# RWKV mixing: the second tile's projections into chunk space are written to the opposite partition halves, and both tiles' matmuls are interleaved

A Trainium2 kernel in raw Bass, reviewed for correctness before it was run.

## The reference

~~~python
import math
import jax, jax.numpy as jnp
from jax import lax
import numpy as np
D_MODEL = 2048
BATCH = 1
SEQ = 256
DEPTH = 2
CHUNK = 64
N_MIXERS = 2
N_A = (DEPTH + 1) // 2
N_B = DEPTH // 2
RMS_EPS = 1e-6
A_HEAD = 64
A_HEADS = D_MODEL // A_HEAD
A_DECAY_LORA = max(32, int(round(1.8 * D_MODEL ** 0.5 / 32)) * 32)
A_AAA_LORA = max(32, int(round(1.8 * D_MODEL ** 0.5 / 32)) * 32)
A_MV_LORA = max(32, int(round(1.3 * D_MODEL ** 0.5 / 32)) * 32)
A_GATE_LORA = max(32, int(round(0.6 * D_MODEL ** 0.8 / 32)) * 32)
A_GN_EPS = A_HEAD * 1e-5
B_HEADS = 16
B_HEAD_DIM = 128
B_KV_RANK = 512
B_IDX_HEADS = 8
B_IDX_DIM = 128
TOPK_MAX = 256
Q_BLOCK = 128
B_Q_W = B_HEADS * B_HEAD_DIM
B_QI_W = B_IDX_HEADS * B_IDX_DIM
B_IN_W = B_Q_W + B_KV_RANK + B_QI_W + B_IDX_DIM + B_IDX_HEADS
B_SCALE = B_HEAD_DIM ** -0.5
B_IDX_W_SCALE = (B_IDX_HEADS ** -0.5) * (B_IDX_DIM ** -0.5)
D_FF = ((8 * D_MODEL // 3 + 255) // 256) * 256
kernel_name = 'hybrid_rwkv7_dsa_adaln_encoder'
def _rmsnorm(x):
    xf = x.astype(jnp.float32)
    return (xf * lax.rsqrt(jnp.mean(xf * xf, axis=-1, keepdims=True) + RMS_EPS)).astype(x.dtype)
def _modulate(x, shift, scale):
    return _rmsnorm(x) * (1 + scale[:, None, :]) + shift[:, None, :]
def _rwkv7_scan(r, w, k, v, kk, a):
    B, T, H, N = r.shape
    def step(S, inp):
        r_t, w_t, k_t, v_t, kk_t, a_t = inp
        sa = jnp.einsum('bhij,bhj->bhi', S, -kk_t)
        S = (S * w_t[:, :, None, :]
             + sa[..., None] * (kk_t * a_t)[:, :, None, :]
             + v_t[..., None] * k_t[:, :, None, :])
        y = jnp.einsum('bhij,bhj->bhi', S, r_t)
        return S, y
    xs = tuple(jnp.moveaxis(t, 1, 0) for t in (r, w, k, v, kk, a))
    S0 = jnp.zeros((B, H, N, N), jnp.float32)
    _, ys = lax.scan(step, S0, xs)
    return jnp.moveaxis(ys, 0, 1)
def _rwkv7_mixer(h, v_first, mu, w_rkv, w0, w1, w2, a0, a1, a2, g1, g2,
                 k_k, k_a, r_k, ln_w, ln_b, w_o, vres):
    B, T, D = h.shape
    f32 = jnp.float32
    h_prev = jnp.pad(h, ((0, 0), (1, 0), (0, 0)))[:, :T]
    dx = h_prev - h
    xr, xw, xk, xv, xa, xg = (h + dx * mu[i] for i in range(6))
    r = xr @ w_rkv[0]
    k = xk @ w_rkv[1]
    v = xv @ w_rkv[2]
    w_log = -jax.nn.softplus(-(w0 + jnp.tanh(xw @ w1) @ w2).astype(f32)) - 0.5
    decay = jnp.exp(-jnp.exp(w_log))
    if vres is None:
        v_first = v
    else:
        v0, v1, v2 = vres
        v = v + (v_first - v) * jax.nn.sigmoid(v0 + (xv @ v1) @ v2)
    a = jax.nn.sigmoid((a0 + (xa @ a1) @ a2).astype(f32))
    g = jax.nn.sigmoid(xg @ g1) @ g2
    def heads(t):
        return t.astype(f32).reshape(B, T, A_HEADS, A_HEAD)
    kk = heads(k * k_k)
    kk = kk / jnp.maximum(jnp.linalg.norm(kk, axis=-1, keepdims=True), 1e-12)
    k = k.astype(f32) * (1 + (a - 1) * k_a)
    r_h, k_h, v_h, w_h, a_h = heads(r), heads(k), heads(v), heads(decay), heads(a)
    y = _rwkv7_scan(r_h, w_h, k_h, v_h, kk, a_h)
    mean = jnp.mean(y, axis=-1, keepdims=True)
    var = jnp.mean(jnp.square(y - mean), axis=-1, keepdims=True)
    y = ((y - mean) * lax.rsqrt(var + A_GN_EPS)).reshape(B, T, D) * ln_w + ln_b
    bonus = jnp.sum(r_h * k_h * r_k, axis=-1, keepdims=True) * v_h
    y = (y + bonus.reshape(B, T, D)) * g
    return y.astype(h.dtype) @ w_o, v_first
def _dsa_mixer(h, w_in, kv_norm, kidx_norm, w_uk, w_uv, w_o):
    B, T, D = h.shape
    f32 = jnp.float32
    proj = h @ w_in
    q, c_kv, q_idx, k_idx, w_idx = jnp.split(
        proj, [B_Q_W, B_Q_W + B_KV_RANK, B_Q_W + B_KV_RANK + B_QI_W,
               B_Q_W + B_KV_RANK + B_QI_W + B_IDX_DIM], axis=-1)
    q = q.reshape(B, T, B_HEADS, B_HEAD_DIM)
    c_kv = _rmsnorm(c_kv) * kv_norm
    q_idx = q_idx.reshape(B, T, B_IDX_HEADS, B_IDX_DIM)
    k_idx = _rmsnorm(k_idx) * kidx_norm
    w_idx = w_idx * B_IDX_W_SCALE
    topk = min(TOPK_MAX, T // 4)
    nb = T // Q_BLOCK
    key_pos = jnp.arange(T, dtype=jnp.int32)
    q_pos = key_pos.reshape(nb, Q_BLOCK)
    def to_blocks(t):
        return jnp.moveaxis(t.reshape((B, nb, Q_BLOCK) + t.shape[2:]), 1, 0)
    def block(args):
        q_b, qi_b, wi_b, pos_b = args
        limit = (pos_b // CHUNK + 1) * CHUNK
        rel = jnp.maximum(jnp.einsum('bqhd,bsd->bqhs', qi_b, k_idx), 0)
        score = jnp.einsum('bqh,bqhs->bqs', wi_b, rel).astype(f32)
        admissible = key_pos[None, :] < limit[:, None]
        score = jnp.where(admissible[None], score, -jnp.inf)
        _, sel = lax.top_k(score, topk)
        valid = sel < limit[None, :, None]
        ckv_sel = jax.vmap(lambda kv, ix: kv[ix])(c_kv, sel)
        q_lat = jnp.einsum('bqhd,hdc->bqhc', q_b, w_uk)
        logits = jnp.einsum('bqhc,bqkc->bqhk', q_lat, ckv_sel).astype(f32) * B_SCALE
        logits = jnp.where(valid[:, :, None, :], logits, -jnp.inf)
        p = jax.nn.softmax(logits, axis=-1).astype(h.dtype)
        o_lat = jnp.einsum('bqhk,bqkc->bqhc', p, ckv_sel)
        o = jnp.einsum('bqhc,hcd->bqhd', o_lat, w_uv)
        return o.reshape(B, Q_BLOCK, B_Q_W)
    o = lax.map(block, (to_blocks(q), to_blocks(q_idx), to_blocks(w_idx), q_pos))
    o = jnp.moveaxis(o, 0, 1).reshape(B, T, B_Q_W)
    return o @ w_o
def _swiglu(h, w1, w3, w2):
    return (jax.nn.silu(h @ w1) * (h @ w3)) @ w2
def setup_inputs(seed: int = 0) -> dict:
    key = jax.random.key(seed)
    ks = iter(jax.random.split(key, 40))
    def nrm(shape, scale):
        return scale * jax.random.normal(next(ks), shape, jnp.float32)
    def unif(shape, lo, hi):
        return jax.random.uniform(next(ks), shape, jnp.float32, lo, hi)
    D = D_MODEL
    n_res = N_A - 1
    return {
        'x': nrm((BATCH, SEQ, D), 1.0),
        'c': nrm((BATCH, D), 1.0),
        'ada_w': nrm((DEPTH, D, 6 * D), D ** -0.5),
        'ada_b': nrm((DEPTH, 6 * D), 0.02),
        'a_mu': unif((N_A, 6, D), 0.0, 1.0),
        'a_w_rkv': nrm((N_A, 3, D, D), D ** -0.5),
        'a_w0': unif((N_A, D), -6.0, -1.0),
        'a_w1': nrm((N_A, D, A_DECAY_LORA), D ** -0.5),
        'a_w2': nrm((N_A, A_DECAY_LORA, D), 0.1 * A_DECAY_LORA ** -0.5),
        'a_a0': nrm((N_A, D), 0.1),
        'a_a1': nrm((N_A, D, A_AAA_LORA), D ** -0.5),
        'a_a2': nrm((N_A, A_AAA_LORA, D), 0.5 * A_AAA_LORA ** -0.5),
        'a_v0': nrm((n_res, D), 0.1),
        'a_v1': nrm((n_res, D, A_MV_LORA), D ** -0.5),
        'a_v2': nrm((n_res, A_MV_LORA, D), 0.5 * A_MV_LORA ** -0.5),
        'a_g1': nrm((N_A, D, A_GATE_LORA), D ** -0.5),
        'a_g2': nrm((N_A, A_GATE_LORA, D), A_GATE_LORA ** -0.5),
        'a_k_k': 0.85 + nrm((N_A, D), 0.05),
        'a_k_a': 1.0 + nrm((N_A, D), 0.05),
        'a_r_k': nrm((N_A, A_HEADS, A_HEAD), 0.1),
        'a_ln_w': 1.0 + nrm((N_A, D), 0.05),
        'a_ln_b': nrm((N_A, D), 0.02),
        'a_w_o': nrm((N_A, D, D), D ** -0.5),
        'b_w_in': nrm((N_B, D, B_IN_W), D ** -0.5),
        'b_kv_norm': 1.0 + nrm((N_B, B_KV_RANK), 0.05),
        'b_kidx_norm': 1.0 + nrm((N_B, B_IDX_DIM), 0.05),
        'b_w_uk': nrm((N_B, B_HEADS, B_HEAD_DIM, B_KV_RANK), B_KV_RANK ** -0.5),
        'b_w_uv': nrm((N_B, B_HEADS, B_KV_RANK, B_HEAD_DIM), B_KV_RANK ** -0.5),
        'b_w_o': nrm((N_B, B_Q_W, D), B_Q_W ** -0.5),
        'f_w1': nrm((DEPTH, D, D_FF), D ** -0.5),
        'f_w3': nrm((DEPTH, D, D_FF), D ** -0.5),
        'f_w2': nrm((DEPTH, D_FF, D), D_FF ** -0.5),
        'final_norm': 1.0 + nrm((D,), 0.05),
    }
def reference(x, c, ada_w, ada_b, a_mu, a_w_rkv, a_w0, a_w1, a_w2, a_a0, a_a1, a_a2,
              a_v0, a_v1, a_v2, a_g1, a_g2, a_k_k, a_k_a, a_r_k, a_ln_w, a_ln_b, a_w_o,
              b_w_in, b_kv_norm, b_kidx_norm, b_w_uk, b_w_uv, b_w_o,
              f_w1, f_w3, f_w2, final_norm):
    mod_all = jnp.einsum('bd,lde->lbe', jax.nn.silu(c), ada_w) + ada_b[:, None, :]
    v_first = None
    for i in range(DEPTH):
        shift1, scale1, gate1, shift2, scale2, gate2 = jnp.split(mod_all[i], 6, axis=-1)
        h = _modulate(x, shift1, scale1)
        j = i // N_MIXERS
        if i % N_MIXERS == 0:
            vres = None if j == 0 else (a_v0[j - 1], a_v1[j - 1], a_v2[j - 1])
            y, v_first = _rwkv7_mixer(h, v_first, a_mu[j], a_w_rkv[j], a_w0[j], a_w1[j], a_w2[j],
                                      a_a0[j], a_a1[j], a_a2[j], a_g1[j], a_g2[j],
                                      a_k_k[j], a_k_a[j], a_r_k[j], a_ln_w[j], a_ln_b[j],
                                      a_w_o[j], vres)
        else:
            y = _dsa_mixer(h, b_w_in[j], b_kv_norm[j], b_kidx_norm[j], b_w_uk[j], b_w_uv[j], b_w_o[j])
        x = x + gate1[:, None, :] * y
        h = _modulate(x, shift2, scale2)
        x = x + gate2[:, None, :] * _swiglu(h, f_w1[i], f_w3[i], f_w2[i])
    return _rmsnorm(x) * final_norm
_drawn_inputs = setup_inputs
def setup_inputs(seed=0):
    import zlib
    import numpy as np
    out = dict(_drawn_inputs(seed))
    spreads = {}
    factors = {'a_w1': 6.82, 'a_w2': 7.269, 'a_ln_b': 5.277, 'b_kv_norm': 3.98, 'b_kidx_norm': 3.303}
    for name, (base, spread) in spreads.items():
        noise = np.random.default_rng([zlib.crc32(name.encode()), seed]).standard_normal(out[name].shape)
        drawn = base * np.exp(spread * noise) if base else spread * noise
        out[name] = __import__('jax').numpy.asarray(drawn.astype(out[name].dtype))
    for name, factor in factors.items():
        out[name] = (out[name] * factor).astype(out[name].dtype)
    return out
~~~

## The kernel before

This version passed the check below.

Parts that the change does not touch are left out, as marked.

~~~python
from contextlib import ExitStack
import concourse.bass as bass
from concourse import mybir
P = 128
T = 256
D = 2048
KT = D // P
FF = 5632
FT = FF // P
HD = 64
C = 64
NC = T // C
COLS = 256
UK = 4
UNIT = UK * COLS
RAW, SPL = 8, 4
EARLY = 8
ADA_FIRST = 48
DEC = -0.6065306597126334
NEG = -3.0e38
TAKEN = -3.3e38
BAR = -1.0e30
TOPK = 64
HEADS, KVR, IH = 16, 512, 8
IDX_SCALE = (IH ** -0.5) * (128 ** -0.5)
ATT_SCALE = 128 ** -0.5
RMS_EPS = 1e-6
GN_EPS = HD * 1e-5
F32 = mybir.dt.float32
F32R = mybir.dt.float32r
ALU = mybir.AluOpType
ACT = mybir.ActivationFunctionType
AX = mybir.AxisListType.X
MUL, ADD, SUB, MAX = ALU.mult, ALU.add, ALU.subtract, ALU.max
PV_MU, PV_W0, PV_A0, PV_KK, PV_KA, PV_RK, PV_LNW, PV_LNB, PV_FN = 0, 96, 112, 128, 144, 160, 176, 192, 208
PV_ADA, PV_KVN, PV_KIN, PV_N = 224, 416, 420, 421
LINEAR_ARMED = ("group_taken0", "group_taken1", "hidden", "hid_lo")
ENTRY_ONLY = ("c_loaded", "c_sigmoid", "silu_made", "x_loaded0", "x_loaded1", "x_squared", "pv_loaded", "constants", "x_normed", "modulated", "made", "rest_taken", "first_used", "first_loaded0", "first_loaded1", "first_loaded2", "first_loaded3")
BESIDE_MIXING = ("ada_loaded0", "ada_loaded1", "ada_added", "mod_ready")
ARMED = frozenset(LINEAR_ARMED)
def one(name):
    return 1 if name in ARMED else 0
def chunks(ap):
    return ap.rearrange("p (c t) -> p c t", c=NC)
class Evac:
# ... lines 46 to 56 left out
    def small_out(self, act, i, g, used):
        p = self.p
        act.wait_ge(p.s("unit_used"), i * 8 + used)
        act.wait_ge(p.s(f"group_taken{g}"), i + (self.c0 + 1))
        p.nc.scalar.activation(self.small[:, g], p.ps[:, 2 * g:2 * g + 2, T:2 * T], ACT.Copy).then_inc(p.s(f"small_out{g}"), 1)
    def halves_added(self, dve, i, g, out):
        p = self.p
# ... lines 64 to 100 left out
class Mixed:
# ... lines 102 to 118 left out
    def mix(self, dve, k, c, out):
        p = self.p
        dve.wait_ge(p.s("mix_m1"), k + (self.m0 + 1))
        p.nc.vector.scalar_tensor_tensor(out, p.hpad[:, bass.ds(k, 1), 0:T], p.pv[:, bass.ds(k + (PV_MU + 16 * self.mu), 1)],
                                         p.m1[:, c % 2:c % 2 + 1, :], MUL, ADD).then_inc(p.s("mixed"), 1)
    def copy(self, act, k, c):
        p = self.p
        act.wait_ge(p.s("mixed"), k + (self.m0 + 1))
        p.nc.scalar.activation(self.hi[:, bass.ds(k, 1), :], p.mixf[:, c:c + 1, :], ACT.Copy).then_inc(p.s("act_hi"), 1)
    def first(self, dve, k):
        if k >= 4:
# ... lines 130 to 272 left out
class Glu(Evac):
# ... lines 274 to 277 left out
    def act(self, act, i, g, used):
# ... lines 279 to 284 left out
        else:
            act.wait_ge(s("hidden"), i + (self.c + 2))
            nc.scalar.activation(p.hid_hi[:, bass.ds(i * 2, 2), :], p.hf[:], ACT.Copy).then_inc(s("hid_hi"), 1)
    def dve(self, dve, i, g, used):
        p, nc, s = self.p, self.p.nc, self.p.s
# ... lines 290 to 326 left out
GROUPS_LAST = Order((0, 4, 1, 5, 2, 6, 3, 7))
class Linear:
# ... lines 329 to 514 left out
    def tensor(self, pe):
# ... lines 516 to 519 left out
        def ordered():
            for n, u in enumerate(self.order.units):
# ... lines 522 to 532 left out
                p.multiply(n, kt, kt * q, 4 * kt, COLS, ((0, P), (P, 2 * P)), self.act_src,
                           (2 * g, 2 * g + 1)).then_inc(s("unit_used"), 1)
        def body(i, starts=False, ends=False):
            for g in range(2):
                pe.wait_ge(s(f"group_taken{g}"), i + (self.c0 + 1))
                for q in range(self.begun if starts and g == 0 else 0, 4):
# ... lines 539 to 544 left out
                    p.multiply(u, kt, kt * q, 4 * kt, COLS, ((0, P), (P, 2 * P)), self.act_src,
                               (2 * g, 2 * g + 1), "tile_done" if ends and u == 7 else None).then_inc(s("unit_used"), 1)
        at = 0
        if self.order:
# ... lines 549 to 560 left out
class Loras:
# ... lines 562 to 565 left out
    def __init__(self, prog, following):
# ... lines 567 to 572 left out
        I = prog.i
# ... lines 574 to 600 left out
    def take(self, act, n):
# ... lines 602 to 605 left out
        if q == 2:
            nc.scalar.activation(self.out(q, t), o, ACT.Copy).then_inc(s("lora_taken"), 1)
            return
        for b in range(2):
# ... lines 610 to 612 left out
    def scalar(self, act):
# ... lines 614 to 620 left out
        act.wait_ge(s("lora_in"), 3)
        nc.scalar.activation(p.lhid[0:96, 1, :], ps[0:96, 5, 0:T], ACT.Copy).then_inc(s("lora_taken"), 1)
        act.wait_ge(s("ada_added"), p.rows_before_mixing)
        for n in range(self.taken_first):
# ... lines 625 to 688 left out
class Entry:
# ... lines 690 to 794 left out
    def m1(self, act, q, k):
# ... lines 796 to 798 left out
        at = 16 * self.inputs[q][0] + k
        p.nc.scalar.activation(p.m1[:, n % 2, :], p.hpad[:, k, 1:T + 1], ACT.Copy, scale=p.omu[:, at:at + 1]).then_inc(p.s("mix_m1"), 1)
    def mix(self, dve, q, k):
        p, n = self.p, self.nth(q, k)
# ... lines 803 to 809 left out
    def high(self, act, k):
        p = self.p
        act.wait_ge(p.s("mixed"), self.nth(1, k) + 1)
        p.nc.scalar.activation(self.inputs[1][1][:, k, 0, :], p.mixf[:, k % 4, :], ACT.Copy).then_inc(p.s("act_hi"), 1)
    def low(self, dve, k):
        p = self.p
# ... lines 816 to 824 left out
    def scalar(self, act):
# ... lines 826 to 846 left out
        act.wait_ge(s("first_used"), 2 * KT - 1)
        nc.scalar.activation(p.ada_ring[:, 0, 0:2 * 512], p.ps[:, 0:2, :].rearrange("p b t -> p (b t)"), ACT.Copy).then_inc(s("group_taken0"), 1)
        act.sem_inc(s("small_out0"), 1)
        act.sem_inc(s("small_out1"), 1)
        act.wait_ge(s("first_used"), 2 * KT)
        nc.scalar.activation(p.ada_ring[:, 1, 0:2 * 512], p.ps[:, 4:6, :].rearrange("p b t -> p (b t)"), ACT.Copy).then_inc(s("rest_taken"), 1)
    def vector(self, dve):
        p, nc, s = self.p, self.p.nc, self.p.s
# ... lines 855 to 858 left out
        def biased(k):
            dve.wait_ge(s("ada_added"), 2 * k + 2)
            both = p.mod[:, 0:2 * KT].rearrange("p (q k) -> p q k", q=2)[:, :, k]
            bias = p.pv[:, PV_ADA:PV_ADA + 2 * KT].rearrange("p (q k) -> p q k", q=2)[:, :, k]
            nc.vector.tensor_tensor(both, both, bias, ADD).then_inc(s("mod_ready"), 1)
        def normed(n):
            nc.vector.tensor_tensor(p.hpad[:, 4 * n:4 * n + 4, 1:T + 1], p.x[:, 4 * n:4 * n + 4, :],
# ... lines 866 to 932 left out
class Attention:
# ... lines 934 to 986 left out
    def square(self, act, n, src):
        self.p.nc.scalar.activation(self.p.isq[:, n, :], src, ACT.Square).then_inc(self.p.s("isq"), 1)
    def inverse(self, act, n, side, scale, dst):
        p, nc, s = self.p, self.p.nc, self.p.s
        act.wait_ge(s("isq_summed"), n + 1)
        nc.scalar.activation(dst, p.ps[:, 3, side], ACT.Ln, scale=scale, bias=p.cst[:, 0:1]).then_inc(s("iln"), 1)
        act.wait_ge(s("iln"), n + 1)
        nc.scalar.activation(dst, dst, ACT.Exp, scale=-0.5).then_inc(s("irstd"), 1)
    def take_expanded(self, act, h):
        p, s = self.p, self.p.s
        act.wait_ge(s("vhp"), h + 1)
        p.nc.scalar.activation(p.kv[:, h].rearrange("p a t -> p (a t)"), p.ps[:, 1 + h % 2, :], ACT.Copy).then_inc(s("kv"), 1)
    def take_half(self, act, h, what):
        if what:
# ... lines 1001 to 1018 left out
    def scalar(self, act):
# ... lines 1020 to 1030 left out
        act.wait_ge(s("unit_used"), self.s0 + 8)
        nc.scalar.activation(p.small_beside_proj[:, 0], ps[:, 4:6, T:2 * T], ACT.Copy).then_inc(s("key_small"), 1)
        act.wait_ge(s("kiw"), 1)
        self.square(act, 4, p.kiw[:, 0, :])
# ... lines 1035 to 1050 left out
        for k in range(HEADS):
# ... lines 1052 to 1054 left out
            if k >= 2:
                act.wait_ge(s("outp"), k - 1)
            nc.scalar.activation(p.pT[k % 2][:], ps[:, 6 + k % 2, 0:3 * P], ACT.Copy).then_inc(s("pT"), 1)
            for h, what in self.plan[k][:1]:
                self.take_half(act, h, what)
# ... lines 1060 to 1066 left out
    def take_out(self, act, k):
        p, s = self.p, self.p.s
        act.wait_ge(s("outp"), k + 1)
        p.nc.scalar.activation(p.hid_hi[:, k:k + 1, :], p.ps[:, 3:4, 0:T], ACT.Copy).then_inc(s("o_hi"), 1)
    def masked(self, dve, k):
        p, nc, s = self.p, self.p.nc, self.p.s
# ... lines 1073 to 1099 left out
    def vector(self, dve):
# ... lines 1101 to 1127 left out
        for qt in range(2):
            nc.vector.memset(p.sco[0:HD, qt, width[qt] - C:width[qt]], NEG).then_inc(s("limited"), 1)
        dve.wait_ge(s("limited"), 2)
        for n in range(TOPK // 8):
# ... lines 1132 to 1292 left out
class Program:
# ... lines 1294 to 1314 left out
    def s(self, name):
        if name not in self.sems:
            self.sems[name] = self.nc.alloc_semaphore(name)
# ... lines 1318 to 1325 left out
    def layout(self):
# ... lines 1327 to 1401 left out
        for j in range(2):
# ... lines 1403 to 1408 left out
            for n in ("A", "DX2", "DX4", "D8B", "VK"):
                if j == 0 and n == "DX2":
                    self.lhid = v("lhid", [P, 4, T], o[0])
                b[n] = rw(f"{n}{j}", [P, 2, NC, HD])
            for n in ("Dd", "W"):
                b[n] = rw(f"{n}{j}", [P, NC, HD])
            for n in ("be", "ka", "vb", "g", "Ls", "Pi", "Pn", "Px", "q1", "rk", "kk", "k2", "rb", "y", "yc", "yr", "yo"):
                b[n] = rw(f"{n}{j}", [P, T])
            for n in ("Rr", "Uu", "S"):
                b[n] = rw(f"{n}{j}", [P, HD])
            b["Pi_end"] = rw(f"Pi_end{j}", [P, 8])
            self.R.append(b)
        assert o[0] <= o_u + 28736, (o[0], o_u + 28736)
# ... lines 1422 to 1434 left out
        self.ps = self.ctx.enter_context(nc.psum_tensor("ps", [P, 8, 512], F32))
        self.scr = nc.dram_tensor("scr", [6, KT, P, T], F32, kind="Internal").ap()
# ... lines 1437 to 1456 left out
    def split_hi(self, act, i, u, s0, p0, n):
        act.wait_ge(self.s(f"unit_loaded{u}"), i * 16 + 16 * (p0 + 1))
        v = s0 + u - SPL + 1
        if not (isinstance(i, int) and i * 8 + v <= 0):
            act.wait_ge(self.s("unit_used"), i * 8 + v)
        self.nc.scalar.activation(self.whi[:, u % SPL, 0:n], self.raw[:, u, 0:n], ACT.Copy).then_inc(self.s("hi_ready"), 1)
    def split_lo(self, dve, i, u, s0, n):
        dve.wait_ge(self.s("hi_ready"), i * 8 + (s0 + u + 1))
# ... lines 1465 to 1557 left out
    def rwkv(self, loras):
        nc, s, ps, R = self.nc, self.mixing_sem, self.ps, self.R
        H = (slice(0, HD), slice(HD, P))
        LEFT, RIGHT = slice(0, T), slice(T, 2 * T)
        def bc(mask):
            return mask[:].unsqueeze(1).to_broadcast([P, NC, HD])
        def bc_pairs(mask):
            return mask[:].unsqueeze(1).to_broadcast([P, NC, 2, HD])
        def bank(j, b, side=LEFT):
            return ps[:, 4 * j + b, side]
        def two(j, b):
            return ps[:, 4 * j + b, :].rearrange("p (q c n) -> p q c n", q=2, c=NC)
        def heads4(ap):
            return ap.rearrange("p (c n) -> p c n", c=NC)
        def pairs_of(j, b):
            return ps[:, 4 * j + b, :].rearrange("p (c q n) -> p c q n", c=NC, q=2)
        mods0 = self.mods_made
        self.mods_made += KT // 2
        s0, p0, c0 = self.split_units, self.pairs, self.cgs
        self.split_ahead = True
        L = KT // 2
        TILES = 2 * KT // L
        HALVES = 2 * TILES
        W = D // 2
# ... lines 1582 to 1596 left out
        def sync(sp):
# ... lines 1598 to 1608 left out
            def tiles(i):
                for j in range(2):
                    for n in ("bon", "vb", "kka"):
                        at(sp, i - 1, n, j)
                    projected(i, j)
# ... lines 1614 to 1635 left out
            ada(0, 4, 5)
            loras.sync_rest(sp, range(8))
            with sp.Fori(0, L - 2) as i:
                body(i, True)
            body(L - 2, False)
            ada(L - 1, 6, 7)
            gates(L - 1)
        def scalar(act):
            def copy(name, dst, src, scale=1.0):
                nc.scalar.activation(dst, src, ACT.Copy, scale=scale).then_inc(s(name), 1)
            def col(i, first, j):
                return self.pv[:, bass.ds(i * 2 + (first + j), 1)]
            def prep_v(i):
                for j in range(2):
                    b = R[j]
                    act.wait_ge(s(f"in_loaded{j}"), i * 32 + 32)
                    past(act, i, "ka")
                    nc.scalar.activation(b["q1"][:], b["in"][:, 1, :], ACT.Copy, scale=col(i, PV_KK, j)).then_inc(s("q1"), 1)
                for j in range(2):
                    at(act, i, "q1", j)
                    nc.scalar.activation(R[j]["kk"][:], R[j]["q1"][:], ACT.Square).then_inc(s("sq"), 1)
            def prep_values(i):
                for j in range(2):
                    past(act, i, "VK")
                    copy("vb", R[j]["vb"][:], R[j]["in"][:, 2, :])
            def prep_exp(i):
                for j in range(2):
                    b = R[j]
                    at(act, i, "Ls", j)
                    past(act, i, "Pi_end")
                    nc.scalar.activation(b["Pi"][:], b["Ls"][:], ACT.Exp, scale=DEC).then_inc(s("Pi"), 1)
                    nc.scalar.activation(b["Pn"][:], b["Ls"][:], ACT.Exp, scale=-DEC).then_inc(s("Pn"), 1)
                    at(act, i, "Lx", j)
                    nc.scalar.activation(b["Px"][:], b["Px"][:], ACT.Exp, scale=DEC).then_inc(s("Px"), 1)
            def prep_norm(i):
                for j in range(2):
                    at(act, i, "ssc", j)
                    nc.scalar.activation(R[j]["rk"][:], R[j]["rk"][:], ACT.Ln, scale=65536.0).then_inc(s("lnk"), 1)
                for j in range(2):
                    at(act, i, "lnk", j)
                    nc.scalar.activation(R[j]["rk"][:], R[j]["rk"][:], ACT.Exp, scale=-0.5, bias=self.cst[:, 2:3]).then_inc(s("rkn"), 1)
            def take_y(i):
                for j in range(2):
                    at(act, i, "Yp", j)
                    past(act, i, "yg")
                    nc.scalar.activation(R[j]["yc"][:], bank(j, 0), ACT.Copy).then_inc(s("y0"), 1)
            def centred_square(i):
                for j in range(2):
                    at(act, i, "y0", j)
                    nc.scalar.activation(R[j]["yr"][:], R[j]["yc"][:], ACT.Square).then_inc(s("ycsq"), 1)
            def log_variance(i):
                for j in range(2):
                    at(act, i, "varp", j)
                    nc.scalar.activation(R[j]["yr"][:], bank(j, 0), ACT.Ln, scale=1.0 / HD, bias=self.cst[:, 1:2]).then_inc(s("lnv"), 1)
            def inverse_root(i):
                for j in range(2):
                    at(act, i, "lnv", j)
                    nc.scalar.activation(R[j]["yr"][:], R[j]["yr"][:], ACT.Exp, scale=-0.5).then_inc(s("rsv"), 1)
            def rounded(i):
                for j in range(2):
                    at(act, i, "yg", j)
                    nc.scalar.activation(self.hid_hi[:, bass.ds(i * 2 + j, 1), :], R[j]["yo"][:].unsqueeze(1), ACT.Copy).then_inc(s("y_hi"), 1)
            def keep(i):
                for j in range(2):
                    at(act, i, "al", j)
                    past(act, i, "Yp")
                    copy("kept", R[j]["rho_al_kept"][:, 1:NC], R[j]["rho_al"][:, 1:NC])
            def evac(i, name, dst, b):
                for j in range(2):
                    at(act, i, name + "p", j)
                    copy(name, R[j][dst][:], two(j, b))
            def stage_M(i, post):
                if post:
                    take_y(i - 1)
                for j in range(2):
                    at(act, i, "M1p", j)
                    copy("Pi_end", R[j]["Pi_end"][:, 0:NC], chunks(R[j]["Pi"][:])[:, :, C - 1])
            def stage_N(i, post, prep):
                if prep:
                    prep_v(i + 1)
                evac(i, "DX2", "DX2", 2)
                if post:
                    centred_square(i - 1)
                evac(i, "VK", "VK", 3)
                if prep:
                    prep_values(i + 1)
                else:
                    self.split_hi(act, 0, 0, s0, p0, UNIT)
                    self.split_hi(act, 0, 1, s0, p0, UNIT)
                evac(i, "DX4", "DX4", 2)
                keep(i)
                if post:
                    log_variance(i - 1)
                evac(i, "D8B", "D8B", 2)
                if post:
                    inverse_root(i - 1)
                if prep:
                    prep_exp(i + 1)
                else:
                    self.split_hi(act, 0, 2, s0, p0, UNIT)
                evac(i, "TZ16", "DX2", 2)
                evac(i, "TZ32", "DX4", 2)
            def stage_C(i, post, prep):
                for c in range(NC):
                    for j in range(2):
                        act.wait_ge(s("Rp"), i * 8 + (2 * c + j + 1))
                        copy("R", R[j]["Rr"][:], bank(j, 2, slice(c * HD, (c + 1) * HD)))
                    if prep and c == 0:
                        prep_norm(i + 1)
                    if c < NC - 1:
                        for j in range(2):
                            act.wait_ge(s("Sp"), i * 6 + (2 * c + j + 1))
                            nc.scalar.activation(R[j]["S"][:], bank(j, 1, slice(c * HD, (c + 1) * HD)), ACT.Copy,
                                                 scale=R[j]["Pi_end"][:, c:c + 1]).then_inc(s("S"), 1)
                    elif post:
                        rounded(i - 1)
            nc.scalar.preload_act_table_set("natural_log_exp_and_others")
            gate = loras.taken_first
            loras.take(act, gate)
            prep_v(0)
            loras.take(act, gate + 1)
            prep_values(0)
# ... lines 1758 to 1782 left out
        def vector(dve):
# ... lines 1784 to 1803 left out
            def prep_c(i, q):
                for j in range(2):
                    at(dve, i, "rbs", j)
                    nc.vector.tensor_scalar(R[j]["rk"][:], bank(j, 0), 1e-24, None, MAX).then_inc(s("ssc"), 1)
                    past2(dve, i, "yb")
                    tt("bon", R[j]["bon"][q][:], bank(j, 0, RIGHT), R[j]["in"][:, 2, :], MUL)
            def prep_d(i, j):
                b = R[j]
                at(dve, i, "Px", j)
                past(dve, i, "M2p")
                past(dve, i, "kept")
                tt("rho", b["rho_al"][:, :, 1], chunks(b["in"][:, 0, :]), chunks(b["Pi"][:]), MUL)
                past(dve, i, "D8Bp")
                tt("ka", b["ka"][:], b["k2"][:], b["Pn"][:], MUL)
            def prep_e(i, j):
                b = R[j]
# ... lines 1820 to 1822 left out
                tt("kka", b["q1"][:], b["kk"][:], b["in"][:, 4, :], MUL)
                tt("al", b["rho_al"][:, :, 0], chunks(b["kk"][:]), chunks(b["Px"][:]), MUL)
                at(dve, i, "kka", j)
                tt("be", b["be"][:], b["q1"][:], b["Pn"][:], MUL)
            def stage_M(i, late=True):
                for j in range(2):
                    b = R[j]
                    at(dve, i, "M1p", j)
                    tt("XE", b["XE"][:], pairs_of(j, 1), bc_pairs(self.m_XE), MUL)
                    at(dve, i, "M3p", j)
                    tt("Dd", b["Dd"][:], heads4(bank(j, 3)), bc(self.m_D), MUL)
                for j in range(2):
                    b = R[j]
                    at(dve, i, "XE", j)
                    tt("P1", b["W"][:], bc(self.ident64), b["XE"][:, :, 0], SUB)
                if late:
                    remainder(i - 2)
            def rest_of_M3(i):
                for j in range(2):
                    tt("A", R[j]["A"][:], heads4(bank(j, 3)).unsqueeze(1).to_broadcast([P, 2, NC, HD]),
                       self.m_A[:].unsqueeze(2).to_broadcast([P, 2, NC, HD]), MUL)
            def keys(i):
                for j in range(2):
                    at(dve, i, "M2p", j)
                    tt("BF", R[j]["BF"][:], pairs_of(j, 1), bc_pairs(self.m_BF), MUL)
            def normed(i):
                for j in range(2):
                    b = R[j]
                    at(dve, i, "rsv", j)
                    tt("yn", b["y"][:], b["yc"][:], b["yr"][:], MUL)
            def gated_in(i, q):
                for j in range(2):
# ... lines 1855 to 1869 left out
            def grow(i, name, b, op, prev):
                for j in range(2):
                    at(dve, i, name + "p", j)
                    at(dve, i, prev, j)
                    tt(name, R[j]["W"][:], R[j]["W"][:], heads4(bank(j, b)), op)
            def adas(i, *ns):
                for n in ns:
# ... lines 1877 to 1907 left out
            def stage_C(i, post, prep):
                for c in range(NC):
                    for j in range(2):
                        dve.wait_ge(s("Up"), i * 8 + (2 * c + j + 1))
                        nc.vector.tensor_copy(R[j]["Uu"][:], bank(j, 3, slice(c * HD, (c + 1) * HD))).then_inc(s("U"), 1)
                    if c == 0:
                        if prep:
                            for j in range(2):
                                prep_d(i + 1, j)
                        ada_sums(i)
                    if c in (1, 2) and prep:
                        prep_e(i + 1, c - 1)
                    if prep and c % 2:
                        adas(i + 1, c // 2)
                    if c == 2 and post:
                        gated(i - 1)
            prep_a(0)
            for j in range(2):
                prep_b(0, j)
            prep_c(0, 0)
            for j in range(2):
                prep_d(0, j)
                prep_e(0, j)
            stage_M(0, False)
            adas(0, 0, 1)
            stage_N(0, 0, False, True)
            stage_C(0, False, True)
            stage_M(1, False)
            for i in range(1, L - 2, 2):
                stage_N(i, 1, True, True)
                stage_C(i, True, True)
                stage_M(i + 1)
                stage_N(i + 1, 0, True, True)
                stage_C(i + 1, True, True)
                stage_M(i + 2)
            stage_N(L - 1, 1, True, False)
            stage_C(L - 1, True, False)
            remainder(L - 2)
            dve.wait_ge(s("ada_half"), L * HALVES)
            dve.sem_inc(s("ada_added"), L * TILES)
            for u in range(2):
                dve.sem_inc(s(f"ada_loaded{u}"), 8 * L * TILES)
            at(dve, L - 1, "Yp", 0)
            for u in range(2):
                self.split_lo(dve, 0, u, s0, UNIT)
            normed(L - 1)
            gated_in(L - 1, 1)
            gated(L - 1)
            remainder(L - 1)
            self.split_lo(dve, 0, 2, s0, UNIT)
        def tensor(pe):
            def go():
                pe.sem_inc(s("go"), 1)
            def both(o, lhsT, rhs, start=True, stop=True):
                for h in H:
                    last = nc.tensor.matmul(o[h], lhsT[h], rhs[h], start=start, stop=stop, skip_group_check=True)
                return last
            def mm4(j, b, side, lhsT, rhs):
                o = bank(j, b, side)
                for c in range(NC):
                    last = both(o[:, c * HD:(c + 1) * HD], lhsT[:, c], rhs[:, c])
                return last
            def turn4(j, b, side, src, ident):
                o = bank(j, b, side)
                for c in range(NC):
                    last = both(o[:, c * HD:(c + 1) * HD], src[:, c], ident)
                return last
            def prep(i, post, j):
                b = R[j]
                if post:
                    at(pe, i - 2, "lnv", j)
                at(pe, i, "sq", j)
                nc.tensor.matmul(bank(j, 0), self.blk[:], b["kk"][:], start=True, stop=True)
                at(pe, i, "rb", j)
                nc.tensor.matmul(bank(j, 0, RIGHT), self.blk[:], b["rb"][:], start=True, stop=True).then_inc(s("rbs"), 1)
            def pairs(j, b, lhsT):
                for c in range(NC):
                    last = both(ps[:, 4 * j + b, c * P:(c + 1) * P], lhsT[:, c], R[j]["rho_al"][:, c].rearrange("p q n -> p (q n)"))
                return last
            def var(i, j):
                at(pe, i, "ycsq", j)
                nc.tensor.matmul(bank(j, 0), self.blk[:], R[j]["yr"][:], start=True, stop=True).then_inc(s("varp"), 1)
            def stage_M(i):
                for j in range(2):
                    b = R[j]
                    at(pe, i, "be", j)
                    go()
                    pairs(j, 1, chunks(b["be"][:])).then_inc(s("M1p"), 1)
                    mm4(j, 3, LEFT, b["rho_al"][:, :, 0], chunks(b["be"][:])).then_inc(s("M3p"), 1)
            def stage_N(i, post, more):
                def needs(j, *names):
                    for n in names:
                        at(pe, i, n, j)
                    go()
                for j in range(2):
                    b = R[j]
                    needs(j, "XE", "Dd")
                    mm4(j, 2, LEFT, b["XE"][:, :, 0], b["Dd"])
                    mm4(j, 2, RIGHT, b["Dd"], b["XE"][:, :, 0]).then_inc(s("DX2p"), 1)
                for j in range(2):
                    pairs(j, 1, chunks(R[j]["ka"][:])).then_inc(s("M2p"), 1)
                for j in range(2):
                    needs(j, "A", "vb")
                    turn4(j, 3, LEFT, chunks(R[j]["vb"][:]), self.centre64)
                    turn4(j, 3, RIGHT, chunks(R[j]["ka"][:]), self.ident64).then_inc(s("VKp"), 1)
                for j in range(2):
                    D2, X2 = R[j]["DX2"][:, 0], R[j]["DX2"][:, 1]
                    needs(j, "DX2")
                    mm4(j, 2, LEFT, X2, D2)
                    mm4(j, 2, RIGHT, D2, X2).then_inc(s("DX4p"), 1)
                for j in range(2) if post else ():
                    var(i - 1, j)
                for j in range(2):
                    needs(j, "P1", "BF")
                    mm4(j, 1, LEFT, R[j]["DX2"][:, 0], R[j]["W"]).then_inc(s("P2p"), 1)
                for j in range(2):
                    D4, X4 = R[j]["DX4"][:, 0], R[j]["DX4"][:, 1]
                    needs(j, "DX4")
                    mm4(j, 2, LEFT, X4, D4)
                    turn4(j, 2, RIGHT, chunks(R[j]["be"][:]), self.minus64).then_inc(s("D8Bp"), 1)
                for j in range(2):
                    needs(j, "P2")
                    mm4(j, 1, LEFT, R[j]["DX4"][:, 0], R[j]["W"]).then_inc(s("P3p"), 1)
                for j in range(2):
                    needs(j, "D8B", "VK", "P3")
                    mm4(j, 3, LEFT, R[j]["D8B"][:, 0], R[j]["W"]).then_inc(s("P4p"), 1)
                if more:
                    prep(i + 1, post, 0)
                for j in range(2):
                    needs(j, "P4")
                    turn4(j, 2, LEFT, R[j]["W"], self.ident64)
                    mm4(j, 2, RIGHT, R[j]["A"][:, 0], R[j]["W"]).then_inc(s("TZ16p"), 1)
                if more:
                    prep(i + 1, post, 1)
                for j in range(2):
                    needs(j, "TZ16")
                    mm4(j, 1, LEFT, R[j]["DX2"][:, 0], R[j]["DX2"][:, 1]).then_inc(s("W32p"), 1)
                for j in range(2):
                    needs(j, "W32")
                    turn4(j, 2, LEFT, R[j]["W"], self.ident64)
                    mm4(j, 2, RIGHT, R[j]["A"][:, 1], R[j]["W"]).then_inc(s("TZ32p"), 1)
                for j in range(2):
                    b = R[j]
                    needs(j, "TZ32")
                    mm4(j, 3, LEFT, b["DX4"][:, 0], b["DX4"][:, 1]).then_inc(s("W64p"), 1)
                    both(bank(j, 2, slice(0, HD)), b["BF"][:, 0, 0], b["VK"][:, 0, 0]).then_inc(s("Rp"), 1)
            def stage_C(i, post, more):
                for c in range(NC):
                    col = slice(c * HD, (c + 1) * HD)
                    for j in range(2) if c else ():
                        b = R[j]
                        o = bank(j, 2, col)
                        both(o, b["BF"][:, c, 0], b["VK"][:, 0, c], start=True, stop=False)
                        if c == 1:
                            at(pe, i, "kept", j)
                        pe.wait_ge(s("S"), i * 6 + (2 * (c - 1) + j + 1))
                        go()
                        both(o, b["rho_al_kept"][:, c, 0], b["S"][:], start=False, stop=True).then_inc(s("Rp"), 1)
                    for j in range(2):
                        b = R[j]
                        o = bank(j, 0, col)
                        if c == 0:
                            if more:
                                at(pe, i + 1, "bon", j)
                            elif post:
                                at(pe, i - 1, "lnv", j)
                            go()
                        both(o, b["VK"][:, 0, c], b["BF"][:, c, 1], start=True, stop=False)
                        if c:
                            both(o, b["S"][:], b["rho_al_kept"][:, c, 1], start=False, stop=False)
                        else:
                            at(pe, i, "W64", j)
                        pe.wait_ge(s("R"), i * 8 + (2 * c + j + 1))
                        go()
                        both(bank(j, 3, col), b["W"][:, c], b["Rr"][:], start=True, stop=True).then_inc(s("Up"), 1)
                    for j in range(2):
                        b = R[j]
                        if c < NC - 1:
                            o = bank(j, 1, col)
                            both(o, b["VK"][:, 1, c], b["VK"][:, 0, c], start=True, stop=False)
                            if c:
                                both(o, self.ident64, b["S"][:], start=False, stop=False)
                            pe.wait_ge(s("U"), i * 8 + (2 * c + j + 1))
                            go()
                            both(o, b["D8B"][:, 1, c], b["Uu"][:], start=False, stop=True).then_inc(s("Sp"), 1)
                        else:
                            pe.wait_ge(s("U"), i * 8 + (2 * c + j + 1))
                            go()
                        last = both(bank(j, 0, col), b["Uu"][:], b["XE"][:, c, 1], start=False, stop=True)
                        if c == NC - 1:
                            last.then_inc(s("Yp"), 1)
            gate = loras.taken_first
# ... lines 2100 to 2126 left out
    def ffn(self, layer, pieces, following):
        I = self.i
# ... lines 2129 to 2138 left out
        linears, up = [], None
        for n, (phase, pairs, kt) in enumerate(phases):
            after = phases[n + 1][0] if n + 1 < len(phases) else following
            if n % 2 == 0:
                prepare = None if n else Normed(self, 6 * layer + 3, 6 * layer + 4)
                up = Glu(self, pairs)
                linears.append(Linear(self, phase, pairs, after, self.act, prepare, up, pieces[n], order=None if n else GROUPS_LAST))
            else:
                linears.append(Linear(self, phase, pairs, after, self.hid, None, AddGated(self, 6 * layer + 5, n == 5, n == 5, n == 5 and layer == 1),
                                      pieces[n], kt, ready=up))
        return linears
# ... lines 2150 to 2155 left out
    def build(self):
        I = self.i
# ... lines 2158 to 2185 left out
        tail_view = w_in.rearrange("(k p) n -> p k n", p=P)
        dsa_tail = dict(source=lambda i, u: (tail_view[:, 2 * u:2 * u + 2, 3584:3720], (2, 136)), size=2 * 136)
        b_w_o = dict(source=self.unit_sources(I["b_w_o"][0]))
        phases = [Linear(self, w_o, 4, self.ffn_first(0), hid, None, AddGated(self, 2, True), [(0, 4, 80)], first_loaded=EARLY,
# ... lines 2190 to 2201 left out
INPUTS = ["x", "c", "ada", "params", "a_w_rkv", "a_w1", "a_w2", "a_a1", "a_a2", "a_g1", "a_g2", "a_w_o", "b_w_in", "b_heads", "b_w_o", "f_w1", "f_w3", "f_w2"]
PARAMS = ["a_mu", "a_w0", "a_a0", "a_k_k", "a_k_a", "a_r_k", "a_ln_w", "a_ln_b", "final_norm", "ada_b", "b_kv_norm", "b_kidx_norm"]
# ... lines 2204 to 2209 left out
def kernel(**inputs):
# ... lines 2211 to 2223 left out
    for name in INPUTS:
        a = np.ascontiguousarray(inputs[name])
        arrays["in_" + name] = a
        aps[name] = nc.dram_tensor("in_" + name, a.shape, mybir.dt.from_np(a.dtype), kind="ExternalInput").ap()
    out = nc.dram_tensor("out", (P, KT * T), F32, kind="ExternalOutput").ap()
# ... lines 2229 to 2232 left out
~~~

## The change

Each of the two tiles holds two heads in partition halves 0-63 and 64-127, and until now every 64x64 matmul used a diagonal block of the PE array. The change sends the second tile's channel-to-time matmuls and its turns of `vb`, `ka` and `be` to the opposite half of PSUM, so they use the off-diagonal blocks and can run beside the first tile's. Tile 1 then stays swapped through the chunk recurrence. `rho_al_kept` and `Pi_end` are copied swapped to match, and `take_y` swaps the result back.

~~~diff
--- before.py
+++ after.py
@@ -1677,9 +1677,14 @@
             def take_y(i):
                 for j in range(2):
                     at(act, i, "Yp", j)
                     past(act, i, "yg")
-                    nc.scalar.activation(R[j]["yc"][:], bank(j, 0), ACT.Copy).then_inc(s("y0"), 1)
+                    b = R[j]
+                    if j == 0:
+                        nc.scalar.activation(b["yc"][:], bank(j, 0), ACT.Copy).then_inc(s("y0"), 1)
+                    else:
+                        nc.scalar.activation(b["yc"][H[1]], bank(j, 0)[H[0]], ACT.Copy)
+                        nc.scalar.activation(b["yc"][H[0]], bank(j, 0)[H[1]], ACT.Copy).then_inc(s("y0"), 1)
             def centred_square(i):
                 for j in range(2):
                     at(act, i, "y0", j)
                     nc.scalar.activation(R[j]["yr"][:], R[j]["yc"][:], ACT.Square).then_inc(s("ycsq"), 1)
@@ -1698,9 +1703,14 @@
             def keep(i):
                 for j in range(2):
                     at(act, i, "al", j)
                     past(act, i, "Yp")
-                    copy("kept", R[j]["rho_al_kept"][:, 1:NC], R[j]["rho_al"][:, 1:NC])
+                    b = R[j]
+                    if j == 0:
+                        copy("kept", b["rho_al_kept"][:, 1:NC], b["rho_al"][:, 1:NC])
+                    else:
+                        nc.scalar.activation(b["rho_al_kept"][H[1], 1:NC], b["rho_al"][H[0], 1:NC], ACT.Copy)
+                        copy("kept", b["rho_al_kept"][H[0], 1:NC], b["rho_al"][H[1], 1:NC])
             def evac(i, name, dst, b):
                 for j in range(2):
                     at(act, i, name + "p", j)
                     copy(name, R[j][dst][:], two(j, b))
@@ -1708,9 +1718,15 @@
                 if post:
                     take_y(i - 1)
                 for j in range(2):
                     at(act, i, "M1p", j)
-                    copy("Pi_end", R[j]["Pi_end"][:, 0:NC], chunks(R[j]["Pi"][:])[:, :, C - 1])
+                    b = R[j]
+                    ends = chunks(b["Pi"][:])[:, :, C - 1]
+                    if j == 0:
+                        copy("Pi_end", b["Pi_end"][:, 0:NC], ends)
+                    else:
+                        nc.scalar.activation(b["Pi_end"][H[1], 0:NC], ends[H[0]], ACT.Copy)
+                        copy("Pi_end", b["Pi_end"][H[0], 0:NC], ends[H[1]])
             def stage_N(i, post, prep):
                 if prep:
                     prep_v(i + 1)
                 evac(i, "DX2", "DX2", 2)
@@ -1957,11 +1973,11 @@
             self.split_lo(dve, 0, 2, s0, UNIT)
         def tensor(pe):
             def go():
                 pe.sem_inc(s("go"), 1)
-            def both(o, lhsT, rhs, start=True, stop=True):
-                for h in H:
-                    last = nc.tensor.matmul(o[h], lhsT[h], rhs[h], start=start, stop=stop, skip_group_check=True)
+            def both(o, lhsT, rhs, start=True, stop=True, turned=0):
+                for h in range(2):
+                    last = nc.tensor.matmul(o[H[h ^ turned]], lhsT[H[h]], rhs[H[h]], start=start, stop=stop, skip_group_check=True)
                 return last
             def mm4(j, b, side, lhsT, rhs):
                 o = bank(j, b, side)
                 for c in range(NC):
@@ -1971,30 +1987,38 @@
                 o = bank(j, b, side)
                 for c in range(NC):
                     last = both(o[:, c * HD:(c + 1) * HD], src[:, c], ident)
                 return last
+            def beside4(b, side, lhsT, rhs, name=None):
+                for c in range(NC):
+                    for j in range(2):
+                        last = both(bank(j, b, side)[:, c * HD:(c + 1) * HD], lhsT(j)[:, c], rhs(j, c), turned=j)
+                        if name and c == NC - 1:
+                            last.then_inc(s(name), 1)
             def prep(i, post, j):
                 b = R[j]
                 if post:
                     at(pe, i - 2, "lnv", j)
                 at(pe, i, "sq", j)
                 nc.tensor.matmul(bank(j, 0), self.blk[:], b["kk"][:], start=True, stop=True)
                 at(pe, i, "rb", j)
                 nc.tensor.matmul(bank(j, 0, RIGHT), self.blk[:], b["rb"][:], start=True, stop=True).then_inc(s("rbs"), 1)
-            def pairs(j, b, lhsT):
+            def pairs(b, lhsT, name):
                 for c in range(NC):
-                    last = both(ps[:, 4 * j + b, c * P:(c + 1) * P], lhsT[:, c], R[j]["rho_al"][:, c].rearrange("p q n -> p (q n)"))
-                return last
+                    for j in range(2):
+                        last = both(ps[:, 4 * j + b, c * P:(c + 1) * P], lhsT(j)[:, c], R[j]["rho_al"][:, c].rearrange("p q n -> p (q n)"), turned=j)
+                        if c == NC - 1:
+                            last.then_inc(s(name), 1)
             def var(i, j):
                 at(pe, i, "ycsq", j)
                 nc.tensor.matmul(bank(j, 0), self.blk[:], R[j]["yr"][:], start=True, stop=True).then_inc(s("varp"), 1)
             def stage_M(i):
                 for j in range(2):
-                    b = R[j]
                     at(pe, i, "be", j)
-                    go()
-                    pairs(j, 1, chunks(b["be"][:])).then_inc(s("M1p"), 1)
-                    mm4(j, 3, LEFT, b["rho_al"][:, :, 0], chunks(b["be"][:])).then_inc(s("M3p"), 1)
+                go()
+                be = lambda j: chunks(R[j]["be"][:])
+                pairs(1, be, "M1p")
+                beside4(3, LEFT, lambda j: R[j]["rho_al"][:, :, 0], lambda j, c: be(j)[:, c], "M3p")
             def stage_N(i, post, more):
                 def needs(j, *names):
                     for n in names:
                         at(pe, i, n, j)
@@ -2003,14 +2027,13 @@
                     b = R[j]
                     needs(j, "XE", "Dd")
                     mm4(j, 2, LEFT, b["XE"][:, :, 0], b["Dd"])
                     mm4(j, 2, RIGHT, b["Dd"], b["XE"][:, :, 0]).then_inc(s("DX2p"), 1)
-                for j in range(2):
-                    pairs(j, 1, chunks(R[j]["ka"][:])).then_inc(s("M2p"), 1)
+                pairs(1, lambda j: chunks(R[j]["ka"][:]), "M2p")
                 for j in range(2):
                     needs(j, "A", "vb")
-                    turn4(j, 3, LEFT, chunks(R[j]["vb"][:]), self.centre64)
-                    turn4(j, 3, RIGHT, chunks(R[j]["ka"][:]), self.ident64).then_inc(s("VKp"), 1)
+                beside4(3, LEFT, lambda j: chunks(R[j]["vb"][:]), lambda j, c: self.centre64)
+                beside4(3, RIGHT, lambda j: chunks(R[j]["ka"][:]), lambda j, c: self.ident64, "VKp")
                 for j in range(2):
                     D2, X2 = R[j]["DX2"][:, 0], R[j]["DX2"][:, 1]
                     needs(j, "DX2")
                     mm4(j, 2, LEFT, X2, D2)
@@ -2020,12 +2043,12 @@
                 for j in range(2):
                     needs(j, "P1", "BF")
                     mm4(j, 1, LEFT, R[j]["DX2"][:, 0], R[j]["W"]).then_inc(s("P2p"), 1)
                 for j in range(2):
-                    D4, X4 = R[j]["DX4"][:, 0], R[j]["DX4"][:, 1]
                     needs(j, "DX4")
-                    mm4(j, 2, LEFT, X4, D4)
-                    turn4(j, 2, RIGHT, chunks(R[j]["be"][:]), self.minus64).then_inc(s("D8Bp"), 1)
+                beside4(2, RIGHT, lambda j: chunks(R[j]["be"][:]), lambda j, c: self.minus64)
+                for j in range(2):
+                    mm4(j, 2, LEFT, R[j]["DX4"][:, 1], R[j]["DX4"][:, 0]).then_inc(s("D8Bp"), 1)
                 for j in range(2):
                     needs(j, "P2")
                     mm4(j, 1, LEFT, R[j]["DX4"][:, 0], R[j]["W"]).then_inc(s("P3p"), 1)
                 for j in range(2):
~~~

## The check

The check is the build for the chip, then a run in the instruction-level simulator with its race detector on. The run must end, and the outputs must be finite and agree with the reference within bounds. The ways it can end:

A. it passes
B. a data race: two accesses to the same memory (SBUF, PSUM or DRAM) that nothing orders, a PSUM bank conflict among them
C. a semaphore race: a wait that different increments can meet, or an increment or clear that is not ordered with a wait and can change what the wait sees
D. deadlock or hang: instructions wait on each other for ever, whether the build finds the cycle, the simulator stops, or the run times out
E. NaN or inf turns up in an output or on the way
F. wrong values: finite, but they differ from the reference by more than the check allows
G. a read of memory that was never written or still holds another tile's data, or an access out of bounds
H. the build refuses the kernel: no space, an operand or instruction that the hardware rules do not allow, or a check of the builder such as low-precision accumulation
I. the chip stops the program with an error

## The review, before the run

**Layout of tile 1 (least trust).** Every operand was traced for j=1.

- The inputs `be`, `ka`, `vb` and `rho_al` keep head h in H[h]. `both(..., turned=j)` reads lhsT and rhs from H[h] and writes H[h^1].
- All five products from channel space are turned: M1, M3, M2, VK left and right, and the right half of D8B. So `XE`, `Dd`, `A`, `BF`, `VK` and `D8B[:, 1]` are all swapped.
- DX2, DX4, P2 to P4, TZ16, TZ32 and W64 combine only swapped operands with `turned=0`, so `W` is swapped. The masks and `ident64`, `minus64`, `centre64` already served both heads alike.
- In stage_C, `Rr`, `Uu` and `S` are swapped. The only channel-space operands left there are `rho_al_kept` and the scale `Pi_end[:, c:c+1]`. Both are now written H[1] from H[0] and H[0] from H[1].
- Y lands swapped in bank 4, and `take_y` undoes it. `yc`, the variance through `blk`, `bon`, `g` and `hid_hi` stay in the original order. `bon` comes from `in` and bank 4 right, which are not turned.
- No place mixes the two orders. `rho_al_kept` chunk 0 is still unwritten and still unread.

**Counts.** M1p, M3p, M2p, VKp and D8Bp each still rise once per j per trip, j=0 before j=1: at c=3 in the interleaved loops, and after each `mm4` for D8Bp. `y0`, `kept` and `Pi_end` still rise once per j, on the second of the two ACT copies. ACT finishes in order, so the first copy is covered. The old code already leaned on this: `prep_d` waits for `Px` only and reads `Pi` and `Pn`. `go` rises once less per trip; no shown line waits on it.

**Deadlock.** stage_M now waits for `be` of both tiles before M1. DVE makes both in `prep_e` at c=1 and c=2 of the preceding stage_C, or before `stage_M(0)`, and neither needs the new trip's M1p. VK waits for `A` and `vb` of both; these follow M3p and earlier ACT work. D8B waits for both DX4 copies, and both DX4p increments are already issued.

**PSUM reuse.**
- Banks 1/5: the S waits at c=3 clear M1, the XE waits clear M2, and the BF waits clear P2.
- Banks 3/7: the U waits clear M3, the A waits clear VK, and the VK waits clear P4.
- Banks 2/6: both DX4 waits come before the right-half writes. Both sides are evacuated only after D8Bp, which follows the right half in PE order.
- When j=0's increment fires, DVE or ACT reads a bank of 0-3 while PE continues that product in 4-7.
- All the turned products have start and stop true, and no accumulation is open in their banks when they run, so none loses its bits.

**Row tiles on one bank.** Tile 0 and tile 1 write different banks, and the two row tiles of tile 1 write different quadrants. The one unsynchronised switch is bank 6, right half turned and then left half unturned. Eight matmuls for j=0 in bank 2 stand between, four on each diagonal block, so the two row tiles do not meet there.

**Reuse of SBUF.** `be` and `ka` are rewritten after `past(dve, i, "D8Bp")`. `rho_al` is rewritten after M2p and kept. `vb` is rewritten after VK. `Pi` is rewritten after Pi_end. All of these still follow the last reader.

**Legality.** The turned tiles are 64x64 at (0,64) and (64,0), with lhsT and rhs on the same start partition. The Trainium skill, "TensorE: Matmul & The Clock Gate", takes the row from the operands and the column from the output, both at multiples of 32. The ACT copies of 64 partitions between starts 0 and 64 have one tensor input and no pointer operand. Shapes agree: [64,256], [64,3,2,64] and [64,4]. The remaining doubt is a builder rule on off-diagonal tiles or on shifted ACT copies.

**Numerics.** Products and sums are the same, only placed elsewhere.

Chances: A 88, B 3, C 1, D 1, E 0.5, F 3, G 0.5, H 2.5, I 0.5.

Forecast: A

## The result

The version failed with a data race.

~~~text
PsumBankConflict: PSUM bank conflict (core 0): PE WRITE(ps) and the earlier PE WRITE(ps) both use PSUM bank 6, partitions 0-31, and nothing orders them: the earlier instruction is PE instruction #1604 and engine PE is only synchronized with PE instructions through #1572. PSUM collision: two Tensor Engine matmuls from different row tiles (stationary operands at SBUF partitions 64 and 0, tiling mode 64x64) write the same PSUM bank quadrant (partitions 0-63 and 0-63) without ordering. The PE array runs different row tiles of one tiling mode concurrently; on trn2 this is NRT error 1004 (PSUM_COLLISION) at 4 or more fp32 columns per matmul and silently wrong sums at 1-2 columns. Order the two with a semaphore wait, or put them on different banks. (neuron-cc's scheduler fences such pairs, in a pass concourse does not run; Tile serializes the accesses to each PSUM bank.)
Prior Instruction I-5882 :  PE Matmult out=[dt.float32@ps_set+3520:[[4096, 64], [1, 64]]] in=[dt.float32@minus64_63_set+4096:[[64, 64], [1, 64]], dt.float32@be1_157_set+16576:[[256, 64], [1, 64]]] start_tensor_calc=True stop_tensor_calc=True tile_size=(64, 64) tile_position=(64, 0) 
Current Instruction I-5891 :  PE Matmult out=[dt.float32@ps_set+3072:[[4096, 64], [1, 64]]] in=[dt.float32@DX41_152_set:[[512, 64], [1, 64]], dt.float32@DX41_152_set+256:[[512, 64], [1, 64]]] start_tensor_calc=True stop_tensor_calc=True tile_size=(64, 64) tile_position=(0, 0) 
  F
~~~

## The repair

A later version passed the same check. Against the failing version:

~~~diff
--- before.py
+++ after.py
@@ -2039,20 +2039,23 @@
                     mm4(j, 2, LEFT, X2, D2)
                     mm4(j, 2, RIGHT, D2, X2).then_inc(s("DX4p"), 1)
                 for j in range(2) if post else ():
                     var(i - 1, j)
                 for j in range(2):
                     needs(j, "P1", "BF")
                     mm4(j, 1, LEFT, R[j]["DX2"][:, 0], R[j]["W"]).then_inc(s("P2p"), 1)
                 for j in range(2):
                     needs(j, "DX4")
-                beside4(2, RIGHT, lambda j: chunks(R[j]["be"][:]), lambda j, c: self.minus64)
-                for j in range(2):
+                beside4(2, RIGHT, lambda j: chunks(R[j]["be"][:]), lambda j, c: self.minus64, "be_turned")
+                for j in range(2):
+                    if j:
+                        at(pe, i, "be_turned", j)
+                        go()
                     mm4(j, 2, LEFT, R[j]["DX4"][:, 1], R[j]["DX4"][:, 0]).then_inc(s("D8Bp"), 1)
                 for j in range(2):
                     needs(j, "P2")
                     mm4(j, 1, LEFT, R[j]["DX4"][:, 0], R[j]["W"]).then_inc(s("P3p"), 1)
                 for j in range(2):
                     needs(j, "D8B", "VK", "P3")
                     mm4(j, 3, LEFT, R[j]["D8B"][:, 0], R[j]["W"]).then_inc(s("P4p"), 1)
                 if more:
                     prep(i + 1, post, 0)
~~~

## Why

**Cause.** In the old `both`, rows H[h] always wrote partitions H[h]. Within a bank, partitions 0-63 therefore received `both`'s 64x64 products only from the row tile at 0. With `o[H[h ^ turned]]`, tile 1's turned products reach partitions 0-63 from the row tile at 64.

Tile 1's bank 2, which is PSUM bank 6, is used both ways within one step:

- `beside4(2, RIGHT, lambda j: chunks(R[j]["be"][:]), lambda j, c: self.minus64)` is turned for j=1.
- `mm4(j, 2, LEFT, R[j]["DX4"][:, 1], R[j]["DX4"][:, 0])` is not turned.

Nothing waits between the two.

**The message, decoded.** A bank is 512 fp32 and a partition of `ps` is 4096.

- The earlier write is at 3520 = 6*512 + 256 + 3*64. That is bank 6, right half, chunk 3, partition 0. Its `be1` operand at 16576 = 64*256 + 192 is partition 64, chunk 3. So it is h=1 of the last turned pair, at `tile_position=(64, 0)`.
- The later write is at 3072 = 6*512. That is bank 6, left half, chunk 0, at `tile_position=(0, 0)`, with both halves of `DX41`. So it is h=0 of the first matmul of `mm4(1, 2, LEFT, ...)`.
- From I-5882 to I-5891 there are eight instructions, exactly tile 0's `mm4` (four chunks, two halves). They write bank 2 and are no wait.

The columns differ, but a PSUM collision goes by bank and quadrant. The printed message names the pair at partitions 0-63. The mirror pair, row tile 0 then 64 onto partitions 64-127, follows from the same loop; the excerpt shows no report of it.

**What PE was synchronised to.** The last wait before the pair is `needs(j, "DX4")` for j=1. It proves that the matmuls up to DX4p are done. The tool says PE is synchronised through #1572 and that the earlier write is #1604. If only matmuls are numbered and `var` issued none, the gap of 32 is 16 for P2 plus 16 for `beside4`, so #1572 is the last matmul of the DX4p group. That wait covers bank 6's older contents but not the turned products issued after it.

**The other tile-1 banks.**

- Bank 5 turns back for P2 behind `needs(j, "P1", "BF")`.
- Bank 7 turns back for P4 behind `needs(j, "D8B", "VK", "P3")`.
- They turn over again at the next stage_M, behind the S and U waits at c=3.

Each of these waits follows an evacuation of the bank, so only bank 6 switched without one.

**The repair.** Passing `"be_turned"` makes `beside4` attach an increment to its last matmul for each tile (only tile 1's are turned). `at(pe, i, "be_turned", j)` under `if j:` makes PE wait for tile 1's before its left half begins. This is a real ordering by completion, on the engine instruction itself, so it cures the condition rather than hiding it.

Tile 0 needs no wait, because its right half is unturned and each row tile keeps to its own quadrants. The added `go()` follows the pattern used after other PE waits; nothing printed shows that it takes part in the ordering. The swapped ACT copies in `take_y`, `keep` and `stage_M` are untouched, and the version with them passed, so the check finds no fault in the swapped layout itself.

**Not settled.** The body of `at` is left out, so its exact threshold is inferred. Whether the two writes would really overlap in time is not shown either.

## On a chip

The Trainium skill, "PSUM — Partial Sum Buffer", says that two TensorE writes from different row tiles of one tiling mode into one bank and quadrant raise error 1004 at four or more fp32 columns, and each matmul here has 64. Whether this pair would meet on a chip is not shown (not run): the skill reports matmuls starting and completing in program order, and eight of them stand between, which may space the pair, but nothing in the code guarantees it.

## The review in hindsight

The review found the place and named the mechanism: "The one unsynchronised switch is bank 6, right half turned and then left half unturned." It then closed the suspicion with "Eight matmuls for j=0 in bank 2 stand between, four on each diagonal block, so the two row tiles do not meet there", gave B 3 and chose A.

The step that failed is taking program distance for order. The check asks whether a wait orders the two writes, and its race detector was part of the stated check. The code shows none: after `needs(j, "DX4")` there is no `at` or `wait_ge` before `mm4(j, 2, LEFT, ...)`, and the DX4 waits cover only DX4p and what came before it. The PSUM page also states the row-tile rule with its bank and quadrant scope, and leaves the synchronisation to software.

The trace of the swapped layout, and the finding that bank 6 was the only unsynchronised switch, were right. The repaired version, which keeps the layout and adds one wait at that place, bears them out.

## What to carry to other kernels

When a change sends matmuls to other blocks of the PE array, list for each PSUM bank and quadrant which row tile writes it, in order. At each change of row tile within one tiling mode, look for a semaphore wait or an explicit drain that covers the last write from the old one. Matmuls in between, different columns and one engine's program order do not satisfy the check. A wait on an earlier evacuation of the same bank does not cover products issued after it.
